# A change to a kernel

A Trainium2 kernel in raw Bass. Each change is traced through the code before it is run; then its result is given, and at the end why.

## The inputs

From the reference program:

~~~python
D_MODEL = 1024
BATCH = 1
SEQ = 512
DEPTH = 1
DEC_BATCH = 1
DEC_SEQ = 1024
PAST_LEN = 128
ATT_HEADS = 4
ATT_QK_DIM = 64
ATT_V_DIM = 2 * ATT_QK_DIM
ATT_WIDTH = ATT_HEADS * ATT_V_DIM
Q_BLOCK = 128
HG_HEADS = 4
HG_K = 128
HG_V = 128
HG_WIDTH = HG_HEADS * HG_V
HG_CHUNK = 64
MIX_WIDTH = ATT_WIDTH + HG_WIDTH
IN_SPLITS = (ATT_HEADS * 2 * ATT_QK_DIM, ATT_HEADS * 2 * ATT_QK_DIM, ATT_WIDTH,
             HG_HEADS * HG_K, HG_HEADS * HG_K, HG_HEADS * HG_K, HG_WIDTH, HG_WIDTH)
IN_WIDTH = sum(IN_SPLITS)
N_EXPERTS = 16
EC_CAPACITY = 2
EXPERT_FF = 1024
EPS = 1e-6
kernel_name = 'hybrid_diffattn_hgrn2_ec_encoder'
_drawn_inputs = setup_inputs
def setup_inputs(seed: int = 0) -> dict:
    key = jax.random.key(seed)
    ks = jax.random.split(key, 20)
    nrm = jax.random.normal
    f32 = jnp.float32
    return {
        'x_prompt': nrm(ks[0], (BATCH, SEQ, D_MODEL), f32),
        'x_sample': nrm(ks[1], (DEC_BATCH, DEC_SEQ, D_MODEL), f32),
        'norm_mix_g': 1.0 + 0.02 * nrm(ks[2], (DEPTH, D_MODEL), f32),
        'w_in': nrm(ks[3], (DEPTH, D_MODEL, IN_WIDTH), f32) * D_MODEL ** -0.5,
        'lambda_q1': 0.1 * nrm(ks[4], (DEPTH, ATT_QK_DIM), f32),
        'lambda_k1': 0.1 * nrm(ks[5], (DEPTH, ATT_QK_DIM), f32),
        'lambda_q2': 0.1 * nrm(ks[6], (DEPTH, ATT_QK_DIM), f32),
        'lambda_k2': 0.1 * nrm(ks[7], (DEPTH, ATT_QK_DIM), f32),
        'diff_subln_g': 1.0 + 0.02 * nrm(ks[8], (DEPTH, ATT_V_DIM), f32),
        'hgrn_lb': 0.5 * nrm(ks[9], (DEPTH, 2, HG_HEADS * HG_K), f32),
        'hgrn_norm_g': 1.0 + 0.02 * nrm(ks[10], (DEPTH, HG_V), f32),
        'w_out': nrm(ks[11], (DEPTH, MIX_WIDTH, D_MODEL), f32) * MIX_WIDTH ** -0.5,
        'norm_ffn_g': 1.0 + 0.02 * nrm(ks[12], (DEPTH, D_MODEL), f32),
        'w_router': nrm(ks[13], (DEPTH, D_MODEL, N_EXPERTS), f32) * D_MODEL ** -0.5,
        'w_gate': nrm(ks[14], (DEPTH, N_EXPERTS, D_MODEL, EXPERT_FF), f32) * D_MODEL ** -0.5,
        'w_up': nrm(ks[15], (DEPTH, N_EXPERTS, D_MODEL, EXPERT_FF), f32) * D_MODEL ** -0.5,
        'w_down': nrm(ks[16], (DEPTH, N_EXPERTS, EXPERT_FF, D_MODEL), f32) * EXPERT_FF ** -0.5,
        'final_norm_g': 1.0 + 0.02 * nrm(ks[17], (D_MODEL,), f32),
    }
def setup_inputs(seed=0):
    import zlib
    import numpy as np
    out = dict(_drawn_inputs(seed))
    spreads = {}
    factors = {'lambda_k1': 3.092,
     'lambda_q2': 3.058,
     'diff_subln_g': 4.29,
     'hgrn_norm_g': 4.728,
     'norm_ffn_g': 4.133,
     'final_norm_g': 2.872}
    for name, (base, spread) in spreads.items():
        noise = np.random.default_rng([zlib.crc32(name.encode()), seed]).standard_normal(out[name].shape)
        drawn = base * np.exp(spread * noise) if base else spread * noise
        out[name] = __import__('jax').numpy.asarray(drawn.astype(out[name].dtype))
    for name, factor in factors.items():
        out[name] = (out[name] * factor).astype(out[name].dtype)
    return out
~~~

## The kernel

This version passes the check below. Parts that the changes do not touch are left out, as marked.

~~~python
import itertools
from contextlib import ExitStack, contextmanager
from dataclasses import dataclass
import numpy as np
import concourse.bass as bass
from concourse import mybir
F32 = mybir.dt.float32
F32R = mybir.dt.float32r
I32 = mybir.dt.int32
U32 = mybir.dt.uint32
ALU = mybir.AluOpType
ACT = mybir.ActivationFunctionType
AX_X = mybir.AxisListType.X
P = 128
D = 1024
DT = D // P
BLK = 512
# ... lines 18 to 20 left out
T_SAMPLE, T_PROMPT = 1024, 512
N_TOK = T_SAMPLE + T_PROMPT
COL_AQ, COL_AK, COL_AV, COL_HQ, COL_HFF, COL_HFB, COL_HI, COL_HG = range(0, 8 * BLK, BLK)
HALF = DT // 2
CUTS = 2
EXPERTS = 16
FF = 1024
FT = FF // P
CAP_SAMPLE, CAP_PROMPT = 2 * T_SAMPLE // EXPERTS, 2 * T_PROMPT // EXPERTS
SLOTS = CAP_PROMPT + CAP_SAMPLE
EPS = 1e-6
LAM_INIT = 0.2
TOP = 8
GROUPS = [0, 96, 64]
# ... lines 35 to 37 left out
BIG = 3.0e38
# ... lines 39 to 44 left out
        half = 1 << (k - 1)
# ... lines 46 to 55 left out
        self.sem, self.end = sem, 0
class Signal:
    def __init__(self, line, per, ahead=True, times=HEADS):
        self.sem, self.per = line.sem, per
        self.fresh = ahead and line.end == 0
        self.start = per if self.fresh else line.end
        line.end = self.start + times * per
    def at(self, i, k):
        return i * self.per + (self.start + k + 1)
# ... lines 65 to 71 left out
        _, signal, k = self.uses[n - 1]
        return signal.sem, signal.at(i if n else i - 1, k)
@contextmanager
def semaphores(nc, prefix):
    made = {}
    def sem(name):
        if name not in made:
            made[name] = Line(nc.alloc_semaphore(f"{prefix}_{name}"))
        return made[name]
    yield sem
    nc.clear_and_free_semaphores([line.sem for line in made.values()])
    nc.all_engine_barrier()
class Carrier:
    def __init__(self, eng, cells, constant):
        self.eng, self.cells, self.constant, self.count = eng, cells, constant[:, 0:1], 0
    def __call__(self, part=slice(None)):
# ... lines 88 to 92 left out
        self.sem, self.shares, self.index = sem, shares, index
        rows = lambda first, end: slice(GROUPS[first], GROUPS[end] + EXPERTS)
        one, two, three, both = rows(0, 0), rows(1, 1), rows(2, 2), rows(2, 1)
        of_s, of_p = CAP_SAMPLE // TOP, CAP_PROMPT // TOP
# ... lines 97 to 99 left out
        last = [(three, table_last[three, :], r * TOP) for r in range(of_p)]
# ... lines 101 to 105 left out
        rows, table, column, what = self.steps[n]
# ... lines 107 to 115 left out
def start_signals(eng, signals):
    for s in signals:
        if s.fresh:
            eng.sem_inc(s.sem, s.start)
def build(nc, x_s, x_p, g_mix, w_in, lq1, lk1, lq2, lk2, subln, lb_cols, hg_norm, w_out, g_ffn,
          w_router, w_gate, w_up, w_down, g_final, masks_in, dist_in, ident_in, out_p, out_s):
    h2_dram = nc.dram_tensor("h2_rows", (N_TOK, D), F32, kind="Internal").ap()
    y_dram = nc.dram_tensor("y_rows", (N_TOK, D), F32, kind="Internal").ap()
    turned_dram = nc.dram_tensor("turned_rows", (D, T_PROMPT), F32, kind="Internal").ap()
    with ExitStack() as whole:
        keep = lambda name, shape, dt=F32: whole.enter_context(nc.sbuf_tensor(name, shape, dt))
        psum = whole.enter_context(nc.psum_tensor("psum", [P, 8 * BLK], F32))
        banks = [psum[:, b * BLK:(b + 1) * BLK] for b in range(8)]
# ... lines 129 to 142 stand in the diff
        self.ins, self.ident, self.minus_half, self.aff, self.shares = ins, ident, minus_half, aff, shares
        self.slope_cols = keep("slope_cols", [P, 2, HEADS])
        self.lb, self.one_minus_lb = keep("lb", [P, 2 * HEADS]), keep("one_minus_lb", [P, 2 * HEADS])
# ... lines 146 to 151 left out
        plain = lambda name: sem(name).sem
# ... lines 153 to 155 left out
    def load_ident(self, sp):
        sp.dma_start(self.ident[:], self.ins["ident"]).then_inc(self.ident_in, 16)
    def loads(self, sp):
        for n, name in enumerate(("lq1", "lk1", "lq2", "lk2")):
            sp.dma_start(self.lam_in[:, n, :], self.ins[name][0].partition_broadcast(P)).then_inc(self.loaded, 16)
        sp.dma_start(self.lb_raw[:], self.ins["lb_cols"]).then_inc(self.loaded, 16)
        sp.dma_start(self.att_g[:], self.ins["subln"].rearrange("o p -> p o")).then_inc(self.loaded, 16)
        sp.dma_start(self.hg_g[:], self.ins["hg_norm"].rearrange("o p -> p o")).then_inc(self.loaded, 16)
# ... lines 164 to 221 left out
def mixer_memory(nc, ctx):
    sb = lambda name, shape, dt=F32: ctx.enter_context(nc.sbuf_tensor(name, shape, dt))
    s, p, o = Memory(), Memory(), Memory()
    T, TP, KB = T_SAMPLE, T_PROMPT, 1024
    v, k_rows = sb("v_rows", [P, T // P, P]), sb("k_rows", [P, T // P, P])
    normed, squares = sb("normed", [P, BC, P]), sb("squares", [P, BLK])
# ... lines 228 to 236 left out
        m.v, m.k_rows, m.normed, m.squares, m.w_hi, m.w_lo, m.small, m.small_n = v, k_rows, normed, squares, w_hi, w_lo, small, small_n
# ... lines 238 to 242 left out
    of_s, of_p, of_o = overlay(nc, ctx, 64 * KB, (
        {"hT_hi": ([P, DT, T], F32R), "hT_lo": ([P, DT, T], F32R)},
        {"hP_hi": ([P, DT, TP], F32R), "hP_lo": ([P, DT, TP], F32R), "hP_raw": ([P, DT, TP], F32), "w_raw_p": ([P, 2, HALF, P], F32)},
        {"wo": ([P, 2, 2, HALF, D], F32R)}))
# ... lines 247 to 251 left out
    of_s, of_p, of_o = overlay(nc, ctx, 32 * KB, (
        {f"{name}{d}": ([P, T], F32) for name in ("q", "k", "f1", "state") for d in range(2)},
        {"mixT_p": ([P, 2 * HEADS, TP], F32), **{f"{name}{d}_p": ([P, TP], F32) for name in ("q", "k", "f1", "state") for d in range(2)}},
        {"mixT_held": ([P, 2 * HEADS, TP], F32), "h2_0": ([P, D], F32), "h2_1": ([P, D], F32), "h2T": ([P, DT, P], F32), "junk_o": ([P, D], F32)}))
    for m, of, end in ((s, of_s, ""), (p, of_p, "_p")):
# ... lines 257 to 260 left out
    o.h2, o.h2T, o.junk = [of_o["h2_0"], of_o["h2_1"]], of_o["h2T"], of_o["junk_o"]
    of_h, of_a, of_p, of_o = overlay(nc, ctx, 24 * KB, (
        {"land3": ([P, T], F32), "land4": ([P, T], F32), "w_raw_s": ([P, 2, HALF, P], F32), "gate": ([P, T], F32),
         "at": ([P, T // P, P], F32), "fup": ([P, 2, BLK], F32)},
        {f"{name}{n}": ([P, T], F32R) for name in ("q_hi", "q_lo", "k_both") for n in range(2)},
        {"gate_p": ([P, TP], F32), "at_p": ([P, TP // P, P], F32), "fup_p": ([P, 2, BLK], F32),
         **{f"{name}{n}_p": ([P, TP], F32R) for name in ("q_hi", "q_lo", "k_both") for n in range(2)}},
# ... lines 268 to 271 left out
    for m, of, end in ((s, of_h, ""), (p, of_p, "_p")):
        m.gate, m.at = of[f"gate{end}"], of[f"at{end}"]
        m.fup = [of[f"fup{end}"][:, d, :] for d in range(2)]
    for m, of, end in ((s, of_a, ""), (p, of_p, "_p")):
# ... lines 276 to 278 left out
    s.g_row, s.junk = (m_state[f"state{d}"] for d in range(2))
    spare = [s.mixT[:, n, :] for n in range(2 * HEADS)]
    p.xt, p.h, p.g_row, p.junk = spare[0:4], spare[4:6], s.g_row, s.junk
    p.turned = [tile.rearrange("p (n c) -> p n c", c=P) for tile in spare[6:8]]
    o.raw = [land[:, n, :] for n in range(3)]
    o.x1, o.xr, o.g_row, o.merging = [of_o["x1_0"], of_o["x1_1"]], [of_o["xr_0"], of_o["xr_1"]], of_o["g_row_o"], of_o["merging"]
    o.mixT = [s.mixT[:, :, t * P:(t + 1) * P] for t in range(T // P)] + [p.mixT[:, :, t * P:(t + 1) * P] for t in range(TP // P)]
    return s, p, o
def normalise(sem, g, T, x, g_mix, consts, tiles, mem, before=None, turned_dram=None):
    NT = T // P
    signal = lambda name, per: Signal(sem(f"n_{name}"), per, ahead=False, times=1)
    x_in = [signal(f"x_in{g}_{t}", 16) for t in range(NT)]
    g_in = before.signals["g_in"] if before else signal("g_in", 16)
    stored = [sem(f"n_stored{s}").sem for s in range(2)]
    squared, powed, scaled, summed = (signal(name, NT) for name in ("squared", "powed", "scaled", "summed"))
    turned, hi_done, lo_done = (signal(name, 2 * NT) for name in ("turned", "hi_done", "lo_done"))
    ss, ms, rstd = (mem.small_n[:, n, :] for n in range(3))
# ... lines 296 to 298 left out
    def load(sp, t):
        sp.dma_start(mem.xt[t][:], x[t * P:(t + 1) * P, :]).then_inc(x_in[t].sem, 16)
# ... lines 301 to 303 left out
        def body(step):
            kind, t = step
            if kind == "turn":
                if g == 0 and t == 0:
                    pe.wait_ge(consts.ident_in, 16)
                pe.wait_ge(scaled.sem, scaled.at(0, t))
                for b in range(2):
                    if t >= len(tiles):
                        read = hi_done if before else lo_done
                        pe.wait_ge(read.sem, read.at(0, 2 * (t - len(tiles)) + b))
                    elif before:
                        pe.wait_ge(before.signals["lo_done"].sem, before.signals["lo_done"].last(0))
                    for n in range(4):
                        mm = pe.transpose(bank(t, b)[:, n * P:(n + 1) * P],
                                          mem.h[t % H][:, (4 * b + n) * P:(4 * b + n + 1) * P], consts.ident[:])
                    mm.then_inc(turned.sem, 1)
# ... lines 320 to 364 left out
        def body(step):
            kind, t = step
            if kind == "square":
                pool.wait_ge(summed.sem, summed.at(0, t))
                pool.tensor_tensor(rstd[:, t:t + 1], ms[:, t:t + 1], consts.minus_half[:, 0:1], ALU.pow).then_inc(powed.sem, 1)
# ... lines 370 to 375 left out
    of = lambda tile, q: tile[:, 2 * q:2 * q + 2, :]
    def loads(sp):
        sp.wait_ge(before.proj.summed.sem, before.proj.summed.last(HEADS - 1))
        for q in range(QUARTERS):
            sp.dma_start(of(mem.hT_raw, q), of(turned_dram.rearrange("(n p) c -> p n c", p=P), q)).then_inc(loaded[q], 16)
    def scalar(act):
        def body(step):
            q = step[1]
            act.wait_ge(loaded[q], 16)
            act.copy(of(mem.hT_hi, q), of(mem.hT_raw, q)).then_inc(hi_done.sem, 1)
        return body
    def vector(dve):
        def body(step):
            q = step[1]
            dve.wait_ge(hi_done.sem, hi_done.at(0, q))
            dve.tensor_tensor(of(mem.hT_lo, q), of(mem.hT_raw, q), of(mem.hT_hi, q).bitcast(F32),
                              ALU.subtract).then_inc(lo_done.sem, 1)
        return body
    nothing = lambda eng: lambda step: None
# ... lines 395 to 397 left out
    def __init__(self, sem, T, cols, ring, by_dve, banks, w_in, mem, before=None, rows=None):
        self.cols, self.ring, self.mem, self.banks, self.before, self.rows = cols, ring, mem, banks, before, rows
# ... lines 400 to 422 left out
    def load(self, sp, j, column, u):
        part = self.w[:, (u % 2) * HALF:(u % 2 + 1) * HALF, self.cols[u // 2]:self.cols[u // 2] + BLK]
        src = part[:, :, 0:P] if column is None else part[:, :, P:][:, :, bass.ds(column, P)]
        if self.before and column is None and u < self.ring:
            if u < self.before.ring:
                last = self.before.units - self.before.ring + u
                sp.wait_ge(self.before.lo.sem, self.before.lo.at(HEADS - 1, last))
            else:
                sp.wait_ge(self.before.summed.sem, self.before.summed.last(HEADS - 1))
        sp.wait_ge(self.lo.sem, self.lo.at(j, u - self.ring))
        sp.dma_start(self.mem.w_raw[u % self.ring], src).then_inc(self.raw_in[u % self.ring].sem, 16)
# ... lines 434 to 446 left out
        tile, half = divmod(u, 2)
# ... lines 448 to 467 left out
        u, b, part = n // (CUTS * self.NB), n // CUTS % self.NB, n % CUTS
# ... lines 469 to 474 left out
def beside(slots, proj, lead=0):
    pieces = CUTS * proj.units * proj.NB
    out, done, passed = [("split", 0)], 0, 0
    counted = lambda step: step[0] not in ("squares", "mean")
    total = sum(map(counted, slots))
    for step in slots:
        out.append(step)
        passed += counted(step)
        upto = lead + (pieces - lead) * passed // total
        for n in range(done, upto):
            out += proj.piece(n)
        done = upto
    return out
def beside_at(slots, proj):
    out = [("split", 0)]
    for step in slots:
# ... lines 491 to 499 left out
    for step in host:
# ... lines 501 to 518 left out
    sem = ctx.enter_context(semaphores(nc, "m"))
# ... lines 520 to 540 left out
    for n, step in enumerate(s for s in h_p.stages[2] if s[0] in ("k_rows", "state")):
# ... lines 542 to 544 left out
    crossing, late = [], 2
    for step in a_s.stages[3]:
# ... lines 547 to 555 left out
    begun = 2 * CUTS * h_s.proj.NB
# ... lines 557 to 561 left out
    for step in a_p.stages[3]:
# ... lines 563 to 571 left out
        for step in turning(T_SAMPLE // P, 2):
            n[0](step)
        made(eng)
        for kind, step in opening:
# ... lines 576 to 597 left out
        for kind, step in ending:
# ... lines 599 to 602 left out
        for step in o_tiles:
# ... lines 604 to 606 left out
        def _(sp):
            load, load_g = n_s.loads
            load(sp, 0)
            load(sp, 1)
            consts.load_ident(sp)
            load_g(sp)
            for t in range(2, T_SAMPLE // P):
                load(sp, t)
            consts.loads(sp)
            load, _ = n_p.loads
            h_s.loads(sp, lambda: [load(sp, t) for t in range(T_PROMPT // P)])
            a_s.loads(sp)
            u_p.loads(sp)
            h_p.loads(sp)
            early, late = o.loads
            a_p.loads(sp, lambda: early(sp))
            late(sp)
        @block.tensor
        def _(pe):
            program(pe, [[k.tensor(pe) for k in pair] for pair in ((n_s, n_p), (h_s, h_p), (a_s, a_p), (u_p,))],
                    o.tensor(pe), consts.tensor)
        @block.scalar
        def _(act):
            program(act, [[k.scalar(act) for k in pair] for pair in ((n_s, n_p), (h_s, h_p), (a_s, a_p), (u_p,))],
                    o.scalar(act), consts.scalar)
        @block.vector
        def _(dve):
            program(dve, [[k.vector(dve) for k in pair] for pair in ((n_s, n_p), (h_s, h_p), (a_s, a_p), (u_p,))],
                    o.vector(dve), consts.vector)
        @block.gpsimd
        def _(pool):
            consts.halves(pool)
            program(pool, [[k.gpsimd(pool) for k in pair] for pair in ((n_s, n_p), (h_s, h_p), (a_s, a_p), (u_p,))],
                    o.gpsimd(pool), consts.gpsimd)
def hgrn(sem, g, T, w_in, masks_in, consts, banks, mem, after, rows):
    plain, sem = sem, lambda name: plain(f"h_{name}")
    NT, NB = T // P, T // BLK
    ident, lb, one_minus_lb, hg_g, carried, minus_half = (
        consts.ident, consts.lb, consts.one_minus_lb, consts.hg_g, consts.carried, consts.minus_half)
    X, FAR, TURN = banks[0:4], banks[4], banks[5]
# ... lines 647 to 659 left out
    squared = Signal(sem("squared"), NB)
# ... lines 661 to 665 left out
    mean = Signal(sem("mean"), NB)
    normed = Signal(sem("normed"), NB)
# ... lines 668 to 672 left out
    powed = Signal(sem("powed"), NB)
# ... lines 674 to 692 left out
        for step in slots:
# ... lines 694 to 710 left out
    ss, ms, rstd = (mem.small[:, n, :] for n in range(8, 11))
# ... lines 712 to 719 left out
        at = BLK - (BLK >> (k - 1))
# ... lines 721 to 724 left out
    def loads(sp, behind_ring=None):
        start_signals(sp, proj.raw_in)
        for u in range(proj.units):
            if u == proj.ring and behind_ring:
                behind_ring()
            proj.load(sp, 0, None, u)
        if after:
            sp.wait_ge(after.signals["biased"].sem, after.signals["biased"].last(HEADS - 1))
        sp.dma_start(mem.masks[:], masks_in).then_inc(mask_in, 16)
        with sp.Fori(0, HEADS - 1) as i:
            column = sp.snap(i * P)
            for u in range(proj.units):
                proj.load(sp, i + 1, column, u)
# ... lines 738 to 1027 left out
def attention(sem, g, T, w_in, dist_in, consts, banks, mem, before):
    plain, sem = sem, lambda name: plain(f"a_{name}")
    NT, NB = T // P, T // BLK
    ident, slope_cols, neg_lam, att_g, carried, minus_half = (
        consts.ident, consts.slope_cols, consts.neg_lam, consts.att_g, consts.carried, consts.minus_half)
# ... lines 1033 to 1045 left out
    squared = Signal(sem("squared"), NB)
# ... lines 1047 to 1052 left out
    normed = Signal(sem("normed"), NB)
    mixed = Signal(sem("mixed"), NB)
    taken = Signal(sem("taken"), 2)
    powed = Signal(sem("powed"), NB)
    last = proj.units * NB
# ... lines 1058 to 1091 left out
    for step in slots:
# ... lines 1093 to 1103 left out
    ss, ms, rstd, inv = small[:, 4, :], small[:, 5, :], small[:, 6, :], small[:, 7, :]
# ... lines 1105 to 1111 left out
    def loads(sp, behind_first=None):
        start_signals(sp, proj.raw_in)
        for u in range(proj.units):
            proj.load(sp, 0, None, u)
        if behind_first:
            behind_first()
        for held in (before.signals["summed_up"], before.signals["placed"]):
            sp.wait_ge(held.sem, held.last(HEADS - 1))
        sp.dma_start(mem.dist[:], dist_in).then_inc(dist_ready, 16)
        with sp.Fori(0, HEADS - 1) as i:
            column = sp.snap(i * P)
            for u in range(proj.units):
                proj.load(sp, i + 1, column, u)
# ... lines 1125 to 1313 left out
        def body(step, i, j):
            kind = step[0]
            if kind == "mean":
                b = step[1]
                pool.wait_ge(scales.sem, scales.at(i, 4 * b + 3))
                pool.wait_ge(normed.sem, normed.at(i, b - 1))
                pool.tensor_tensor(rstd[:, 0:BC], ms[:, 8:8 + BC], minus_half[:, 0:BC], ALU.pow).then_inc(powed.sem, 1)
# ... lines 1321 to 1324 left out
def project_out(sem, xs, w_out, g_ffn, w_router, consts, banks, mem, aff, aff_last, shares, index, index_cols, gate_cols, h2_dram, y_dram, before_h, before):
    NT = N_TOK // P
# ... lines 1327 to 1343 left out
    SUMS, TURNS, LOGITS, TURNED = (banks[6:8], banks[0:2]), banks[2:4], banks[4], banks[5]
# ... lines 1345 to 1399 left out
    def load(sp, n):
        sp.dma_start(mem.raw[slot[n]][:], w_out[0, order[n] * P:(order[n] + 1) * P, :]).then_inc(w_in[slot[n]], 16)
# ... lines 1402 to 1540 left out
        def body(step):
            kind, t = step[0:2]
            if kind == "mean":
                pool.wait_ge(mean, t + 1)
                pool.tensor_tensor(rstd[:, t:t + 1], ms[:, t:t + 1], minus_half[:, 0:1], ALU.pow).then_inc(powed, 1)
            elif kind == "back":
                pool.wait_ge(chosen.sem, chosen.ends[2])
                pool.tensor_copy(back_index[one, :], index[two, 0:P][:, ::-1]).then_inc(backed, 1)
                pool.tensor_copy(index_f[one, :], index[one, 0:P]).then_inc(backed, 1)
                pool.tensor_copy(index_f[three, low], index[three, FIRST]).then_inc(backed, 1)
            elif kind == "split":
                u = t
                pool.wait_ge(m_hi, u + 1)
                pool.tensor_tensor(mem.w_lo[:, u % 2, :, :], mixed_half(u),
                                  mem.w_hi[:, u % 2, :, :].bitcast(F32), ALU.subtract).then_inc(m_lo, 1)
        return body
    def vector(dve):
        def body(step):
# ... lines 1559 to 1600 left out
            elif kind == "merge":
# ... lines 1602 to 1610 left out
                dve.tensor_tensor(later[at], second, first, ALU.is_gt).then_inc(merged, 1)
                dve.scalar_tensor_tensor(apart[at], back_index[at], float(before), index_f[at], ALU.add,
                                         ALU.subtract).then_inc(merged, 1)
                for to in results:
                    dve.tensor_tensor(best[to], first, second, ALU.max).then_inc(merged, 1)
                dve.wait_ge(merged, done + 2)
                dve.tensor_tensor(apart[at], apart[at], later[at], ALU.mult).then_inc(merged, 1)
                done += 3 + len(results)
                dve.wait_ge(merged, done)
                for to in reversed(results):
                    dve.tensor_tensor(index_f[to], index_f[at], apart[at], ALU.add).then_inc(merged, 1)
                dve.wait_ge(columns_turned, t + 1)
                of = slice(0, EXPERTS)
                if t:
                    dve.tensor_scalar(index_cols[:, 0, :], SUMS[t][0][:, of], float(T_SAMPLE), None, ALU.add).then_inc(columns, 1)
# ... lines 1626 to 1636 stand in the diff
        raw = sb("raw", [P, RAW, FF])
        w_hi, w_lo = sb("we_hi", [P, PARTS, FF], F32R), sb("we_lo", [P, PARTS, FF], F32R)
        rows_p, rows_s = sb("rows_p", [P, D]), sb("rows_s", [P, D])
# ... lines 1640 to 1647 left out
        low_rows = sb("low_rows", [CAP_PROMPT, D])
        result_p, result_s = sb("result_p", [CAP_PROMPT, D]), sb("result_s", [P, D])
        carried_act = sb("carried_act", [P, 1])
        carried_pool = sb("carried_pool", [P, 6])
# ... lines 1652 to 1657 stand in the diff
        turned = Signal(sem("turned"), 2 * 4)
        x_hi_made, x_lo_made = Signal(sem("x_hi_made"), 2 * 4), Signal(sem("x_lo_made"), 2 * 4)
        gate_first, up_first = Signal(sem("gate_first"), 2 * 4), Signal(sem("up_first"), 2 * 4)
        gate_sum, silued = Signal(sem("gate_sum"), 2 * 4), Signal(sem("silued"), 2 * 4)
        up_sum, product = Signal(sem("up_sum"), 2 * 4), Signal(sem("product"), 2 * 4)
        hid_hi_made, hid_lo_made = Signal(sem("hid_hi_made"), 2 * 4), Signal(sem("hid_lo_made"), 2 * 4)
        scaled_low, scaled_p, scaled_s = (Signal(sem(s), 2 * 2) for s in ("scaled_low", "scaled_p", "scaled_s"))
        indexed = Signal(sem("indexed"), 4 + 2)
# ... lines 1666 to 1671 stand in the diff
        def pair_of_banks(p, stage, b):
            first = 4 * ((p + {"gate": 0, "up": 1}[stage]) % 2) + 2 * b
            both = psum[:, first * BLK:(first + 2) * BLK].rearrange("p (n c) -> p n c", c=BLK)
# ... lines 1675 to 1681 stand in the diff
            for p in range(2):
                for n in range(UNITS):
                    ahead = n + PARTS - 1
                    if ahead < UNITS:
                        out.append(("split", i, p, ahead))
                    elif not (last and p == 1):
                        out.append(("split", *next_of(i, p), ahead - UNITS))
                    out.append(("unit", i, p, n))
                    if n in after:
# ... lines 1691 to 1697 stand in the diff
            body("turn", 0, 0)
# ... lines 1699 to 1709 stand in the diff
            if p == 0:
                return [(parts[0][:, tiles, :], slice(CAP_PROMPT, TILE)), (parts[1][:, tiles, 0:CAP_PROMPT], slice(0, CAP_PROMPT))]
            return [(parts[1][:, tiles, CAP_PROMPT:SLOTS], slice(2 * CAP_PROMPT, TILE))]
        with nc.Block() as block:
# ... lines 1714 to 1722 stand in the diff
                            if n < 4 * Q:
                                w, h = (w_gate, w_up)[n // Q % 2], n // (2 * Q)
                                at = (n % Q) * 2 * P
                                src = w[0, bass.ds(e, 1), at:at + 2 * P, h * BLK:(h + 1) * BLK].rearrange("e (a p) f -> p (e a) f", p=P)
                                to = raw[:, s, :].rearrange("p (a f) -> p a f", f=BLK)
                            else:
# ... lines 1729 to 1736 stand in the diff
                def body(kind, i, p, n=None):
                    if kind == "turn":
                        pe.wait_ge(gathered.sem, gathered.at(i, 16 * p + 31))
# ... lines 1740 to 1747 left out
                    elif kind == "unit":
                        s = n % PARTS
                        pe.wait_ge(lo.sem, lo.at(i, p * UNITS + n))
                        if n < 4 * Q:
# ... lines 1752 to 1754 left out
                            elif n == Q:
                                pe.wait_ge(scaled_p.sem, scaled_p.at(i, 2 * p - 1))
# ... lines 1757 to 1790 left out
            def _(act):
                start_signals(act, [hi, x_hi_made, gate_first, up_first, silued, hid_hi_made, scaled_low, scaled_s])
                def body(kind, i, p, n=None):
# ... lines 1794 to 1817 left out
                    elif kind == "silu":
                        for e in (4 * p + 2 * n, 4 * p + 2 * n + 1):
                            act.wait_ge(gate_sum.sem, gate_sum.at(i, e))
                            part = silu[:, 2 * (e % 4):2 * (e % 4) + 2, :]
                            act.activation(part, part, ACT.Silu).then_inc(silued.sem, 1)
                    elif kind == "high":
                        act.wait_ge(used.sem, used.at(i, p * UNITS - 1))
                        for e in (4 * p + 2 * n, 4 * p + 2 * n + 1):
                            part = (slice(None), slice(2 * (e % 4), 2 * (e % 4) + 2), slice(None))
# ... lines 1827 to 1830 left out
                    elif kind == "result":
                        act.wait_ge(used.sem, used.at(i, p * UNITS + UNITS - 1))
                        act.wait_ge(written.sem, written.at(i, p - 1))
                        act.copy(carried_act[:], minus_half[:, 0:1])
                        for h in range(2):
                            act.activation(low_rows[:, h * BLK:(h + 1) * BLK], half(p, "down")[h][CAP_PROMPT:P, :], ACT.Copy,
                                           scale=gate_cols[CAP_PROMPT:P, 0, bass.ds(2 * i + p, 1)]).then_inc(scaled_low.sem, 1)
# ... lines 1838 to 1843 stand in the diff
                start_signals(dve, [lo, x_lo_made, gate_sum, up_sum, product, hid_lo_made, scaled_p])
                def body(kind, i, p, n=None):
                    if kind == "split":
                        dve.wait_ge(hi.sem, hi.at(i, p * UNITS + n))
# ... lines 1848 to 1863 left out
                    elif kind == "up":
                        for b in range(2):
# ... lines 1866 to 1869 left out
                            dve.tensor_tensor(part, part, second, ALU.add).then_inc(up_sum.sem, 1)
                        for b in range(2):
                            e = 4 * p + 2 * n + b
                            part = (slice(None), slice(2 * (e % 4), 2 * (e % 4) + 2), slice(None))
                            dve.wait_ge(up_sum.sem, up_sum.at(i, e))
                            dve.wait_ge(silued.sem, silued.at(i, e))
                            dve.tensor_tensor(hid[part], hid[part], silu[part], ALU.mult).then_inc(product.sem, 1)
                    elif kind == "low":
                        for e in (4 * p + 2 * n, 4 * p + 2 * n + 1):
                            part = (slice(None), slice(2 * (e % 4), 2 * (e % 4) + 2), slice(None))
# ... lines 1880 to 1883 left out
                    elif kind == "result":
                        for h in range(2):
                            dve.wait_ge(scaled_low.sem, scaled_low.at(i, 2 * p + h))
# ... lines 1887 to 1892 stand in the diff
                start_signals(pool, [indexed, written])
                carry = Carrier(pool, carried_pool, minus_half)
                def body(kind, i, p, n=None):
                    if kind == "gather":
# ... lines 1897 to 1899 left out
                        pool.tensor_copy(index_p[:, p:p + 1], index_cols[0:CAP_PROMPT, 0, e]).then_inc(indexed.sem, 1)
                        pool.tensor_copy(index_s[:, p:p + 1], index_cols[:, 1, e]).then_inc(indexed.sem, 1)
# ... lines 1902 to 1913 left out
                    elif kind == "result":
                        pool.wait_ge(scaled_p.sem, scaled_p.at(i, 2 * p + 1))
                        pool.wait_ge(scaled_s.sem, scaled_s.at(i, 2 * p + 1))
                        carry()
                        for rows, index in ((result_p, index_p), (result_s, index_s)):
                            pool.indirect_dma_start(y_dram, bass.IndirectOffsetOnAxis(ap=index[:, p:p + 1], axis=0), rows[:], None,
# ... lines 1920 to 1987 stand in the diff
    a = {name: np.ascontiguousarray(v) for name, v in inputs.items()}
    arrays = {
        "x_s": a["x_sample"].reshape(T_SAMPLE, D), "x_p": a["x_prompt"].reshape(T_PROMPT, D),
# ... lines 1991 to 2002 left out
    out_p = nc.dram_tensor("out_prompt", (T_PROMPT, D), F32, kind="ExternalOutput").ap()
# ... lines 2004 to 2007 left out
~~~

## The check

Each version is built for the chip and then run in the instruction-level simulator with its race detector on. The run must end, and the outputs must be finite and agree with the reference within bounds. A version can fail by a data race, a semaphore race, a deadlock, NaN or inf, wrong values, a read of memory that it has not written, or a refusal by the build. The simulator fills memory that was never written with NaN and refuses most reads of bytes that still belong to an earlier tile. The race detector takes semaphore waits and drains, with what follows from them, as order. Queue order serves between TensorE's matmuls and transposes, except in the row-tile case below; on another engine it does not order a compute instruction's write after an earlier compute instruction's read, whatever the distance. It also counts as data races, when nothing orders them, two engines on one PSUM bank and 32-partition quadrant, reads included; two matmuls from different row tiles of one tiling mode into one bank and quadrant; and two Pool instructions in which different Q7 cores both read or both write the same 16 partitions, the cores being counted from each operand's start partition. A wait on an engine's compute instruction covers its earlier compute instructions. Most reads of SBUF or PSUM bytes last written under another tensor's name are refused, padding included.

## Change 1, to the kernel above

~~~diff
--- before.py
+++ after.py
@@ -129,14 +129,13 @@
         ident = keep("ident", [P, P])
         aff, aff_last = keep("aff", [CHOICE_ROWS, T_SAMPLE // 2]), keep("aff_last", [CHOICE_ROWS, HALF_P])
         shares, index = keep("shares", [CHOICE_ROWS, P]), keep("index", [CHOICE_ROWS, P], U32)
-        index_cols, gate_cols = keep("index_cols", [P, 2, EXPERTS], I32), keep("gate_cols", [P, 2, EXPERTS])
+        index_cols, gate_cols = keep("index_cols", [P, 3, EXPERTS], I32), keep("gate_cols", [P, 2, EXPERTS])
         minus_half = keep("minus_half", [P, BC])
         with ExitStack() as mixer:
             mix(nc, mixer, x_s, x_p, g_mix, w_in, lq1, lk1, lq2, lk2, subln, lb_cols, hg_norm, w_out, g_ffn, w_router,
                 masks_in, dist_in, ident_in, ident, minus_half, psum, banks, aff, aff_last, shares, index, index_cols, gate_cols, h2_dram, y_dram, turned_dram)
         with ExitStack() as ffn:
-            experts(nc, ffn, w_gate, w_up, w_down, ident, minus_half, psum, banks, index_cols, gate_cols, h2_dram, y_dram)
-        finish(nc, g_final, minus_half, y_dram, out_p, out_s)
+            experts(nc, ffn, w_gate, w_up, w_down, g_final, ident, minus_half, psum, banks, index_cols, gate_cols, h2_dram, y_dram, out_p, out_s)
 class Constants:
     def __init__(self, nc, ctx, sem, ident, minus_half, aff, shares, ins):
         keep = lambda name, shape: ctx.enter_context(nc.sbuf_tensor(name, shape, F32))
@@ -1626,11 +1625,18 @@
                 else:
                     dve.tensor_copy(index_cols[:, 1, :], SUMS[t][0][:, of]).then_inc(columns, 1)
                 dve.tensor_copy(gate_cols[:, 1 - t, :], SUMS[t][1][:, of]).then_inc(columns, 1)
+                if t:
+                    dve.tensor_copy(index_cols[:, 2, :], SUMS[t][0][:, of]).then_inc(columns, 1)
         return body
     return Heads(None, (early, beside, tiles), (early_loads, late_loads), tensor, scalar, vector, gpsimd, {})
-def experts(nc, ctx, w_gate, w_up, w_down, ident, minus_half, psum, banks, index_cols, gate_cols, h2_dram, y_dram):
+def experts(nc, ctx, w_gate, w_up, w_down, g_final, ident, minus_half, psum, banks, index_cols, gate_cols, h2_dram, y_dram, out_p, out_s):
     RAW, PARTS, PAIRS, UNITS = 8, 4, EXPERTS // 2, 3 * DT
     Q = DT // 2
+    LATE, SLOTS_Y, NT = 4, 4, N_TOK // P
+    FIRST_LATE = EXPERTS - LATE
+    LOOPED = FIRST_LATE // 2
+    of_tiles = [16, 19, 22, 25, 28, 40, 43, 46, 49, 52, 66, 68]
+    of_late = [(62, 64), (70, 72), (89, 90)]
     with ExitStack() as c:
         sem = c.enter_context(semaphores(nc, "e"))
         sb = lambda name, shape, dt=F32: c.enter_context(nc.sbuf_tensor(name, shape, dt))
@@ -1652,6 +1658,20 @@
         index_p = sb("index_p", [CAP_PROMPT, 2], I32)
         index_s = sb("index_s", [P, 2], I32)
         index_both = sb("index_both", [P, 1], I32)
+        y, g_row, junk = sb("y", [P, SLOTS_Y, D]), sb("g_row", [P, D]), sb("junk", [P, D])
+        late_s, late_p = sb("late_s", [P, 2, D]), sb("late_p", [CAP_PROMPT, 2, D])
+        ss, ms, rstd = (sb(name, [P, NT + 2 * LATE]) for name in ("ss", "ms", "rstd"))
+        when = {**{q: u for q, u in enumerate(of_tiles)}, **{NT + 2 * f + part: us[part] for f, us in enumerate(of_late) for part in range(2)}}
+        in_turn = sorted(when, key=lambda q: when[q]) + [NT + 2 * LATE - 2, NT + 2 * LATE - 1]
+        rank = {q: n + 1 for n, q in enumerate(in_turn)}
+        beside = lambda u, later: [q for q in in_turn if when.get(q) == u - later]
+        def rows_at(q):
+            if q < NT:
+                return y[:, q % SLOTS_Y, :]
+            f, part = divmod(q - NT, 2)
+            return (late_p if part else late_s)[:, f % 2, :]
+        def column(of, q):
+            return of[0:CAP_PROMPT if q >= NT and (q - NT) % 2 else P, q:q + 1]
         raw_in = [Signal(sem(f"raw_in{s}"), 2 * 16 * UNITS // RAW) for s in range(RAW)]
         hi, lo = Signal(sem("hi"), 2 * UNITS), Signal(sem("lo"), 2 * UNITS)
         used = Signal(sem("used"), 2 * UNITS)
@@ -1666,6 +1686,10 @@
         gathered = Signal(sem("gathered"), 32 + 16, ahead=False)
         scattered = Signal(sem("scattered"), 2 * 32, ahead=False)
         written = Signal(sem("written"), 2)
+        plain = lambda name: sem(name).sem
+        y_in, y_out = [plain(f"y_in{s}") for s in range(SLOTS_Y)], [plain(f"y_out{s}") for s in range(SLOTS_Y)]
+        late_in, late_out = ([[plain(f"{name}{n}_{part}") for part in range(2)] for n in range(2)] for name in ("late_in", "late_out"))
+        g_in, squared, mean, powed, normed, last_sum = (plain(s) for s in ("g_in", "squared", "mean", "powed", "normed", "last_sum"))
         def half(p, stage):
             first = (p + {"gate": 0, "up": 1, "down": 0, "turn": 1}[stage]) % 2
             return banks[4 * first:4 * first + 4]
@@ -1675,7 +1699,7 @@
             return [both[:, :, part * SLOTS:(part + 1) * SLOTS] for part in range(2)]
         def next_of(i, p):
             return (i, 1) if p == 0 else (i + 1, 0)
-        def pair_steps(i, last):
+        def pair_steps(i, late, last):
             out = []
             after = {Q - 1: ("gate", 0), Q: ("silu", 0), 2 * Q - 1: ("up", 0), 2 * Q: ("high", 0), 2 * Q + 1: ("low", 0),
                      3 * Q - 1: ("gate", 1), 3 * Q: ("silu", 1), 4 * Q - 1: ("up", 1), 4 * Q: ("high", 1), 4 * Q + 1: ("low", 1)}
@@ -1691,7 +1715,10 @@
                         out.append((after[n][0], i, p, after[n][1]))
                     if n == 4 * Q + 2 and not (last and p == 1):
                         out.append(("turn", *next_of(i, p)))
-                out.append(("result", i, p))
+                    if late:
+                        u = (2 * i + p - FIRST_LATE) * UNITS + n
+                        out += [(kind, i, p, q) for later, kind in enumerate(("square", "mean", "norm")) for q in beside(u, later)]
+                out.append(("last" if last and p == 1 else "result", i, p))
             return out
         def run(eng, body):
             body("gather", 0, 0)
@@ -1699,11 +1726,12 @@
             body("gather", 0, 1)
             for n in range(PARTS - 1):
                 body("split", 0, 0, n)
-            with eng.Fori(0, PAIRS - 1) as i:
-                for step in pair_steps(i, False):
+            with eng.Fori(0, LOOPED) as i:
+                for step in pair_steps(i, False, False):
                     body(*step)
-            for step in pair_steps(PAIRS - 1, True):
-                body(*step)
+            for i in range(LOOPED, PAIRS):
+                for step in pair_steps(i, True, i == PAIRS - 1):
+                    body(*step)
         TILE = 2 * CAP_PROMPT + CAP_SAMPLE
         two_tiles = lambda bank: bank[:].rearrange("p (n c) -> p n c", c=TILE)
         def turned_parts(p, parts, tiles):
@@ -1714,9 +1742,23 @@
             @block.sync
             def _(sp):
                 start_signals(sp, raw_in)
-                def loads(i):
+                def load(t):
+                    s = t % SLOTS_Y
+                    if t == 0:
+                        sp.dma_start(g_row[:], g_final.partition_broadcast(P)).then_inc(g_in, 16)
+                    before = FIRST_LATE - 1 + max(0, of_tiles[t] - 5) // UNITS
+                    sp.wait_ge(written.sem, written.at(before // 2, before % 2))
+                    if t >= SLOTS_Y:
+                        sp.wait_ge(y_out[s], 16 * (t // SLOTS_Y))
+                    sp.dma_start(y[:, s, :], y_dram[t * P:(t + 1) * P, :]).then_inc(y_in[s], 16)
+                def store(t):
+                    s = t % SLOTS_Y
+                    to = out_s[t * P:(t + 1) * P, :] if t < T_SAMPLE // P else out_p[t * P - T_SAMPLE:(t + 1) * P - T_SAMPLE, :]
+                    sp.wait_ge(normed, rank[t])
+                    sp.dma_start(to, y[:, s, :]).then_inc(y_out[s], 16)
+                def loads(i, late):
                     for p in range(2):
-                        e = sp.snap(2 * i + p)
+                        e = 2 * i + p if late else sp.snap(2 * i + p)
                         for n in range(UNITS):
                             sp.wait_ge(lo.sem, lo.at(i, p * UNITS + n - RAW))
                             s = n % RAW
@@ -1729,8 +1771,20 @@
                                 at = (n - 4 * Q) * P
                                 src, to = w_down[0, bass.ds(e, 1), at:at + P, :].rearrange("e p f -> p e f"), raw[:, s:s + 1, :]
                             sp.dma_start(to, src).then_inc(raw_in[s].sem, 16)
-                with sp.Fori(0, PAIRS) as i:
-                    loads(i)
+                            if late:
+                                u = (e - FIRST_LATE) * UNITS + n
+                                for t in range(NT):
+                                    if of_tiles[t] == u - 10:
+                                        store(t)
+                                for t in range(NT):
+                                    if of_tiles[t] == u - 2:
+                                        load(t)
+                with sp.Fori(0, LOOPED) as i:
+                    loads(i, False)
+                for i in range(LOOPED, PAIRS):
+                    loads(i, True)
+                for s in range(SLOTS_Y):
+                    sp.wait_ge(y_out[s], 16 * (NT // SLOTS_Y))
             @block.tensor
             def _(pe):
                 start_signals(pe, [used, turned])
@@ -1838,6 +1892,27 @@
                         for h in range(2):
                             act.activation(result_s[:, h * BLK:(h + 1) * BLK], half(p, "down")[2 + h][:], ACT.Copy,
                                            scale=gate_cols[:, 1, bass.ds(2 * i + p, 1)]).then_inc(scaled_s.sem, 1)
+                    elif kind == "square":
+                        q = n
+                        if q < NT:
+                            act.wait_ge(y_in[q % SLOTS_Y], 16 * (q // SLOTS_Y + 1))
+                        elif q < NT + 2 * LATE - 2:
+                            f, part = divmod(q - NT, 2)
+                            act.wait_ge(late_in[f % 2][part], 16 * (f // 2 + 1))
+                        else:
+                            act.wait_ge(last_sum, (2, 6)[(q - NT) % 2])
+                        if rank[q] > 1:
+                            act.wait_ge(squared, rank[q] - 1)
+                        rows = rows_at(q)
+                        act.activation(junk[0:rows.shape[0], :], rows, ACT.Square, accum_out=column(ss, q)).then_inc(squared, 1)
+                    elif kind == "last":
+                        act.wait_ge(used.sem, used.at(i, p * UNITS + UNITS - 1))
+                        act.wait_ge(scaled_p.sem, scaled_p.at(i, 2 * p - 1))
+                        for h in range(2):
+                            act.activation(low_rows[:, h * BLK:(h + 1) * BLK], half(p, "down")[h][CAP_PROMPT:P, :], ACT.Copy,
+                                           scale=gate_cols[CAP_PROMPT:P, 0, EXPERTS - 1:EXPERTS]).then_inc(scaled_low.sem, 1)
+                        for q in in_turn[-2:]:
+                            body("square", i, p, q)
                 run(act, body)
             @block.vector
             def _(dve):
@@ -1887,6 +1962,39 @@
                             dve.scalar_tensor_tensor(result_p[:, h * BLK:(h + 1) * BLK], half(p, "down")[h][0:CAP_PROMPT, :],
                                                      gate_cols[0:CAP_PROMPT, 0, bass.ds(2 * i + p, 1)],
                                                      low_rows[:, h * BLK:(h + 1) * BLK], ALU.mult, ALU.add).then_inc(scaled_p.sem, 1)
+                    elif kind == "mean":
+                        dve.wait_ge(squared, rank[n])
+                        dve.tensor_scalar(column(ms, n), column(ss, n), 1.0 / D, EPS, ALU.mult, ALU.add).then_inc(mean, 1)
+                    elif kind == "norm":
+                        rows = rows_at(n)
+                        if rank[n] == 1:
+                            dve.wait_ge(g_in, 16)
+                        dve.wait_ge(powed, rank[n])
+                        dve.scalar_tensor_tensor(rows, rows, column(rstd, n), g_row[0:rows.shape[0], :],
+                                                 ALU.mult, ALU.mult).then_inc(normed, 1)
+                    elif kind == "last":
+                        of_s, of_p = in_turn[-2:]
+                        f, e = LATE - 1, slice(EXPERTS - 1, EXPERTS)
+                        dve.wait_ge(used.sem, used.at(i, p * UNITS + UNITS - 1))
+                        dve.wait_ge(late_in[f % 2][0], 16 * (f // 2 + 1))
+                        for h in range(2):
+                            part = rows_at(of_s)[:, h * BLK:(h + 1) * BLK]
+                            dve.scalar_tensor_tensor(part, half(p, "down")[2 + h][:], gate_cols[:, 1, e], part,
+                                                     ALU.mult, ALU.add).then_inc(last_sum, 1)
+                        dve.wait_ge(late_in[f % 2][1], 16 * (f // 2 + 1))
+                        for h in range(2):
+                            part = rows_at(of_p)[:, h * BLK:(h + 1) * BLK]
+                            dve.scalar_tensor_tensor(part, half(p, "down")[h][0:CAP_PROMPT, :], gate_cols[0:CAP_PROMPT, 0, e], part,
+                                                     ALU.mult, ALU.add).then_inc(last_sum, 1)
+                        body("mean", i, p, of_s)
+                        for h in range(2):
+                            part = rows_at(of_p)[:, h * BLK:(h + 1) * BLK]
+                            dve.wait_ge(scaled_low.sem, scaled_low.at(i, 2 * p + h))
+                            dve.wait_ge(last_sum, 3 + h)
+                            dve.tensor_tensor(part, part, low_rows[:, h * BLK:(h + 1) * BLK], ALU.add).then_inc(last_sum, 1)
+                        body("norm", i, p, of_s)
+                        body("mean", i, p, of_p)
+                        body("norm", i, p, of_p)
                 run(dve, body)
             @block.gpsimd
             def _(pool):
@@ -1920,68 +2028,57 @@
                                                     compute_op=ALU.add).then_inc(scattered.sem, 16)
                         pool.wait_ge(scattered.sem, scattered.at(i, 32 * p + 31))
                         pool.sem_inc(written.sem, 1)
-                def with_gathers(i, last):
+                def power(q):
+                    pool.wait_ge(mean, rank[q])
+                    pool.tensor_tensor(column(rstd, q), column(ms, q), minus_half[0:column(ms, q).shape[0], 0:1], ALU.pow).then_inc(powed, 1)
+                def fetch(f):
+                    e = FIRST_LATE + f - (f == LATE - 1)
+                    pool.wait_ge(written.sem, written.at(e // 2, e % 2))
+                    column_of = slice(FIRST_LATE + f, FIRST_LATE + f + 1)
+                    for part, (rows, of) in enumerate(((late_s, index_cols[:, 1, column_of]), (late_p, index_cols[0:CAP_PROMPT, 0, column_of]))):
+                        if f >= 2:
+                            pool.wait_ge(late_out[f % 2][part], 16 * (f // 2))
+                        pool.indirect_dma_start(rows[:, f % 2, :], None, y_dram, bass.IndirectOffsetOnAxis(ap=of, axis=0)
+                                                ).then_inc(late_in[f % 2][part], 16)
+                def put(f):
+                    column_of = slice(FIRST_LATE + f, FIRST_LATE + f + 1)
+                    if f == 0:
+                        for s in range(SLOTS_Y):
+                            pool.wait_ge(y_out[s], 16 * (NT // SLOTS_Y))
+                    for part, (rows, to, of) in enumerate(((late_s, out_s, index_cols[:, 1, column_of]),
+                                                           (late_p, out_p, index_cols[0:CAP_PROMPT, 2, column_of]))):
+                        if f:
+                            pool.wait_ge(late_out[(f - 1) % 2][part], 16 * ((f - 1) // 2 + 1))
+                        pool.wait_ge(normed, rank[NT + 2 * f + part])
+                        pool.indirect_dma_start(to, bass.IndirectOffsetOnAxis(ap=of, axis=0), rows[:, f % 2, :], None
+                                                ).then_inc(late_out[f % 2][part], 16)
+                def late_steps(f):
+                    begin, end = (0 if f == 0 else f * UNITS + 5), (f + 1) * UNITS + 5
+                    of_items = [(power, q) for q in in_turn if q in when and begin <= when[q] < end]
+                    if f == LATE - 2:
+                        return [(fetch, 0), (fetch, 1)] + of_items
+                    if f == LATE - 1:
+                        return [(put, 0), (fetch, 2), (put, 1)] + of_items + [(fetch, 3), (put, 2)]
+                    return of_items
+                body("gather", 0, 0)
+                body("gather", 0, 1)
+                with pool.Fori(0, LOOPED) as i:
                     for p in range(2):
                         body("result", i, p)
-                        if not last:
+                        body("gather", i + 1, p)
+                for f in range(LATE):
+                    i, p = divmod(FIRST_LATE + f, 2)
+                    for act_of, n in late_steps(f):
+                        act_of(n)
+                    if f < LATE - 1:
+                        body("result", i, p)
+                        if i + 1 < PAIRS:
                             body("gather", i + 1, p)
-                body("gather", 0, 0)
-                body("gather", 0, 1)
-                with pool.Fori(0, PAIRS - 1) as i:
-                    with_gathers(i, False)
-                with_gathers(PAIRS - 1, True)
-def finish(nc, g_final, minus_half, y_dram, out_p, out_s):
-    NT = N_TOK // P
-    SLOTS_Y = 4
-    with ExitStack() as c:
-        lines = c.enter_context(semaphores(nc, "f"))
-        sem = lambda name: lines(name).sem
-        sb = lambda name, shape: c.enter_context(nc.sbuf_tensor(name, shape, F32))
-        y, out, junk, g_row = sb("y", [P, SLOTS_Y, D]), sb("out", [P, SLOTS_Y, D]), sb("junk", [P, D]), sb("g_row", [P, D])
-        ss, ms, rstd = sb("ss", [P, NT]), sb("ms", [P, NT]), sb("rstd", [P, NT])
-        y_in, y_out = [sem(f"y_in{s}") for s in range(SLOTS_Y)], [sem(f"y_out{s}") for s in range(SLOTS_Y)]
-        g_in, squared, mean, powed, normed = sem("g_in"), sem("squared"), sem("mean"), sem("powed"), sem("normed")
-        with nc.Block() as block:
-            @block.sync
-            def _(sp):
-                sp.dma_start(g_row[:], g_final.partition_broadcast(P)).then_inc(g_in, 16)
-                for t in range(NT):
-                    if t >= SLOTS_Y:
-                        sp.wait_ge(normed, t - SLOTS_Y + 1)
-                    sp.dma_start(y[:, t % SLOTS_Y, :], y_dram[t * P:(t + 1) * P, :]).then_inc(y_in[t % SLOTS_Y], 16)
-            @block.scalar
-            def _(act):
-                def store(t):
-                    to = out_s[t * P:(t + 1) * P, :] if t < T_SAMPLE // P else out_p[t * P - T_SAMPLE:(t + 1) * P - T_SAMPLE, :]
-                    act.wait_ge(normed, t + 1)
-                    act.dma_start(to, out[:, t % SLOTS_Y, :]).then_inc(y_out[t % SLOTS_Y], 16)
-                for t in range(NT):
-                    act.wait_ge(y_in[t % SLOTS_Y], 16 * (t // SLOTS_Y + 1))
-                    if t:
-                        act.wait_ge(squared, t)
-                    act.activation(junk[:], y[:, t % SLOTS_Y, :], ACT.Square, accum_out=ss[:, t:t + 1]).then_inc(squared, 1)
-                    if t >= 2:
-                        store(t - 2)
-                store(NT - 2)
-                store(NT - 1)
-                for s in range(SLOTS_Y):
-                    act.wait_ge(y_out[s], 16 * (NT // SLOTS_Y))
-            @block.gpsimd
-            def _(pool):
-                for t in range(NT):
-                    pool.wait_ge(mean, t + 1)
-                    pool.tensor_tensor(rstd[:, t:t + 1], ms[:, t:t + 1], minus_half[:, 0:1], ALU.pow).then_inc(powed, 1)
-            @block.vector
-            def _(dve):
-                dve.wait_ge(g_in, 16)
-                for t in range(NT):
-                    dve.wait_ge(squared, t + 1)
-                    dve.tensor_scalar(ms[:, t:t + 1], ss[:, t:t + 1], 1.0 / D, EPS, ALU.mult, ALU.add).then_inc(mean, 1)
-                    dve.wait_ge(powed, t + 1)
-                    if t >= SLOTS_Y:
-                        dve.wait_ge(y_out[t % SLOTS_Y], 16 * (t // SLOTS_Y))
-                    dve.scalar_tensor_tensor(out[:, t % SLOTS_Y, :], y[:, t % SLOTS_Y, :], rstd[:, t:t + 1], g_row[:],
-                                             ALU.mult, ALU.mult).then_inc(normed, 1)
+                power(NT + 2 * LATE - 2)
+                power(NT + 2 * LATE - 1)
+                put(LATE - 1)
+                for part in range(2):
+                    pool.wait_ge(late_out[(LATE - 1) % 2][part], 16 * ((LATE - 1) // 2 + 1))
 def kernel(**inputs):
     import concourse.bacc as bacc
     from concourse.bass_utils import run_bass_kernel_spmd
~~~

### Trace

1. The diff, in order.
- `build`: `index_cols` grows to `[P, 3, EXPERTS]`; `experts` takes `g_final`, `out_p` and `out_s`; the `finish` call goes.
- `project_out`, merge: for t=1 one more copy, `SUMS[1][0]` to `index_cols[:, 2, :]`, with one more `columns` increment.
- `experts`: new `y`, `g_row`, `junk`, `late_s`, `late_p`, `ss/ms/rstd`; tables `of_tiles`, `of_late`, `rank`; 22 semaphores.
- `pair_steps`/`run`: `Fori` covers pairs 0..5; pairs 6 and 7 are unrolled with steps `square`, `mean`, `norm`, and `last` for expert 15.
- SP: y loads and stores among the weight loads.
- ACT and DVE: the new steps and `last`.
- Pool: `power`, `fetch`, `put`, `late_steps`; `finish` is deleted.

2. Space. New tensors in `experts`, bytes per partition: y 16384, g_row 4096, junk 4096, late_s 8192, late_p 8192, statistics 240: 41200. Printed older tensors: raw 32 KiB, w_hi/w_lo 32, rows 8, low_rows 4, results 8. The rest is left out, so no total can be formed. Per-expert tensors of width 192 are 6 KiB each, and half a dozen leave ample distance to the roughly 208 KiB that the Trainium skill (SBUF) gives.

3. Ranks. `when`: tiles 0..9 at u=16,19,22,25,28,40,43,46,49,52; q12 at 62, q13 at 64, tile 10 at 66, tile 11 at 68, q14 at 70, q15 at 72, q16 at 89, q17 at 90; then q18, q19. Ranks are 1..20. The last norm inside the steps is at u=92, below 96. Every `squared`, `mean`, `powed` and `normed` increment comes from one engine in rank order, so each count means one item.

4. Does a y load race with a scatter? `written.start`=2, so expert 11 gives `written.at(5,1)` = 10+2+1+1 = 14, which is 2 plus twelve increments. Tiles 0..4 have (u-5)//24=0 and wait for expert 11. The scatter of expert 12 stands behind `late_steps(0)`, whose powers are when<29: tiles 0..4. Each power waits on `mean`, that on `squared`, that on `y_in`, so all five loads have landed. Tiles 5..9: (35..47)//24=1, expert 12; the powers for 29..52 precede result 13. Tiles 10, 11: 61//24=63//24=2, expert 13; their powers, with those of fetches 0 and 1, precede result 14. Expert 15 is never scattered. Closed by `pool.wait_ge(mean, rank[q])`.

5. Does SP deadlock? `of_tiles[t] == u - 2` puts load(0) at u=18, while ACT squares it at step 16. SP at 18 needs split 10, issued at step 7, so it is reached; load(0) there also waits for expert 11's `written`. store(0) at 26 waits for norm rank 1 at step 18, which needs raw up to 21, already issued. load(4) at 30 waits `y_out[0]`≥16 from store(0); its square is at step 28, and before it SP blocks only on store(1) at 29, which waits for step 21. load(5) at 42 waits for written 12, which needs mean step 29. load(8) at 51 needs store(4) at 38. load(10) at 68 needs written 13 (mean step 53) and store(6) at 53. store(10) is at 76 and store(11) at 78, waiting for norm step 70. Each wait points to an earlier step.

6. Does the delayed Pool starve the others? result(6,0) now follows mean step 29. ACT's result for expert 13 waits for written 12 at step 47, later. gather(7,0) is needed by the turn at step 42; gather(7,1), behind mean step 53, by the turn at step 66. ACT's result for expert 14 at step 71 waits for written 13, ready after 53. result(7,0) stands behind mean step 73, and no later step waits for written 14 except `fetch(2)` and `fetch(3)` on Pool. The norm at 42 needs Pool past gather(7,0), whose destination rows were turned by step 18 of expert 12. No cycle appears. The gather body's waits are partly left out.

7. Late slots. fetch(0) and fetch(1) raise `late_in[0]`, `late_in[1]` to 16. put(0) waits for all `y_out`≥48 (three stores per slot) and normed 11, 12. fetch(2) waits `late_out[0]`≥16. put(1) waits `late_out[0]`≥16 and normed 15, 16. The powers of q16 and q17 follow (squares at 89 and 90 wait `late_in[0]`≥32). fetch(3) waits `late_out[1]`≥16. put(2) brings `late_out[0]` to 32; put(3) waits for it and brings `late_out[1]` to 32, which the tail waits for. Writes to output rows by different puts are ordered pairwise, and the tile stores come before all of them.

8. Are the values right? A row of experts 12 and 13 is complete at fetch(0), issued after result 13. A row also chosen by 14 is rewritten by put(2), fetched after written 14. A row chosen by 15 is rewritten by put(3), from y after expert 14 plus expert 15's term in SBUF. `y_dram` prompt rows use column set 0 with the 1024 offset; `out_p` uses set 2 without it. Within one DMA, rows are one expert's choices and therefore unique, as the Trainium skill (DMA) requires of scatters. The values match the old order apart from fp32 sum order.

9. `last`. DVE waits for `used` of the final unit, then `late_in[1][0]`≥32. last_sum 1,2 is the sample part; 3,4 the prompt part. The adds of `low_rows` wait for `scaled_low` and last_sum 3 and 4, giving 5, 6. ACT writes `low_rows` after `scaled_p.at(7,1)`, DVE's last read for expert 14, then squares q18 at last_sum 2 and q19 at 6. DVE's mean(q18) needs squared 19, available before the adds. norm(q18) needs power 19, for which Pool is free after put(2). No circle.

10. PSUM in `last`: ACT reads down banks 0,1 on partitions 64..127; DVE reads banks 2,3 whole and banks 0,1 on partitions 0..63. The quadrants differ, and the Trainium skill (PSUM) lets different quadrants of one bank be accessed together. PE has finished by `used`. Each DVE instruction has one PSUM tensor input. Closed.

11. In-place work. `square` reads rows that `norm` overwrites; `norm` waits powed, hence squared. `junk` is shared, and each square waits for `squared` of the one before. `norm` rank 1 waits `g_in`. `power` writes a fresh `rstd` column. Prompt items use `[0:64]` throughout, starting at partition 0.

12. Indices and clears. `index_cols[:, 2, :]` is written in the mixer block before its closing barrier, and `fetch`/`put` slices are `[P,1]` or `[64,1]` int32 columns. Any wait on `columns`, and the order of the merges, is left out; on the printed lines the extra copy comes last in the t=1 branch. All new DMA semaphores reach their final counts under a wait before the clear: g_in by DVE, y_in by ACT, y_out by SP, late_in by ACT or DVE, late_out by Pool.

13. `result` places `carry()` before its indirect DMA; `fetch` and `put` do not. Is order lost? The waits stand directly before the DMA on the issuing engine, and the data come through counted semaphores (`normed`, `written`, `late_out`). The purpose of the carrier is in left-out lines; order needs only the waits. The unrolled calls pass plain integers where pair 7 already did on the compute engines; `e` on SP is a plain integer now, used by `bass.ds(e, 1)`.

14. Weighing. No fault was found. The riskiest new access is the y tile load beside the accumulating scatter on `y_dram`, closed by `power`'s wait on `mean` before each `body("result", ...)`. The remainder is the unseen use of `columns` and the missing carriers. The forecast is a pass.

Verdict before the run: it passes the check (chance of passing: 82 in 100).

### Result

The version passed the check.

## Why change 1 passed

A near version failed with a data race:

~~~text
RaceCondition: Single-core race (core 0)
WRITE(y_rows) without proper synchronization with prior op READ(y_rows) that updates e_y_in3 to 16, but this WRITE only waited on e_y_in3 >= 0 since its last clear or decrement (288 increments before that are not counted). Both are SDMA packets (numbered per (queue, engine) ring, over the whole run, in the order their producers registered them): prior is packets on HWDGE queue of SP (qSPDynamicHW) engines 0,1,2,3,4,5,6,7,8,9,10,11,12,13,14,15 (#529 on engine 0); current is packet #46 on SWDGE queue 0 (qPoolDynamic) engine 0: different DMA queues, and nothing but a waited semaphore orders packe [cut]
[cut]
~~~

From that version to this one:

~~~diff
--- before.py
+++ after.py
@@ -1636,6 +1636,6 @@
     FIRST_LATE = EXPERTS - LATE
     LOOPED = FIRST_LATE // 2
-    of_tiles = [16 + 9 * t // 2 for t in range(NT)]
-    of_late = [(62, 63), (67, 68), (89, 90)]
+    of_tiles = [16, 19, 22, 25, 28, 40, 43, 46, 49, 52, 66, 68]
+    of_late = [(62, 64), (70, 72), (89, 90)]
     with ExitStack() as c:
         sem = c.enter_context(semaphores(nc, "e"))
@@ -1747,5 +1747,6 @@
                     if t == 0:
                         sp.dma_start(g_row[:], g_final.partition_broadcast(P)).then_inc(g_in, 16)
-                        sp.wait_ge(written.sem, written.at(LOOPED - 1, 1))
+                    before = FIRST_LATE - 1 + max(0, of_tiles[t] - 5) // UNITS
+                    sp.wait_ge(written.sem, written.at(before // 2, before % 2))
                     if t >= SLOTS_Y:
                         sp.wait_ge(y_out[s], 16 * (t // SLOTS_Y))
@@ -2053,8 +2054,8 @@
                                                 ).then_inc(late_out[f % 2][part], 16)
                 def late_steps(f):
-                    of_items = [(power, q) for q in in_turn if q in when and f * UNITS <= when[q] < (f + 1) * UNITS]
+                    begin, end = (0 if f == 0 else f * UNITS + 5), (f + 1) * UNITS + 5
+                    of_items = [(power, q) for q in in_turn if q in when and begin <= when[q] < end]
                     if f == LATE - 2:
-                        begun = [n for n, (_, q) in enumerate(of_items) if q < NT]
-                        return of_items[:begun[-3]] + [(fetch, 0), (fetch, 1)] + of_items[begun[-3]:]
+                        return [(fetch, 0), (fetch, 1)] + of_items
                     if f == LATE - 1:
                         return [(put, 0), (fetch, 2), (put, 1)] + of_items + [(fetch, 3), (put, 2)]
~~~

The easiest place to break is `y_dram`: `load(t)` reads tiles on SP's queue while Pool scatters late experts into the same rows. The message states the deciding rule: packets on different DMA queues are ordered only by a waited semaphore. The DMA page agrees.

In the near version `16 + 9 * t // 2` puts tile 3 at 29, so `load(3)` follows weight load 31. Only t=0 waited on `written`. `late_steps(0)` took powers with `when` below 24, tiles 0 and 1, so expert 12's scatter could go out with no wait covering tile 3. The first 16 on `e_y_in3` is tile 3's load. The write is likely expert 12's scatter, since tile 3's power stood before expert 13's.

Now both sides use the same edge. `max(0, of_tiles[t] - 5) // UNITS` chooses the scatter a load must follow, and `begin <= when[q] < end`, with edges at 29, 53 and 77, puts its power before the next scatter: tiles 0..4 before expert 12, 5..9 before 13, 10 and 11 before 14. `pool.wait_ge(mean, rank[q])` carries the order through mean, square and `y_in`. The late fetches 0 and 1 come before their powers, so they too finish before expert 14's scatter.

On a chip. No chip run of this version is shown, and a pass in the simulator leaves that open.

The trace in hindsight. The forecast was right, by the real cause: step 4 grouped tiles by scatter and closed on the wait in `power`.

Step 5 is false in "before it SP blocks only on store(1) at 29": `store(0)` at 26 waits on `normed`, and every weight load waits on `lo`. All point to earlier steps.

Step 10 is false in "down banks 0,1" and "banks 2,3": for p=1 `half(p, "down")` is banks 4 to 7, so ACT reads 4 and 5, DVE reads 6 and 7 whole. The quadrant argument holds.

The run settles, for the build and the simulator, the space sum of step 2, the left-out gather waits of step 6, the doubt about `columns` in step 12 and the missing carriers of step 13.

To carry over. When DMA reads of a DRAM tensor are interleaved with accumulating scatters on another queue, list for each read the scatter it must follow and the semaphore wait that holds back the next scatter, and check that both group the reads by the same edges.
